# A change to a kernel

A Trainium2 kernel in Tile. Each change is traced through the code before it is run; then its result is given, and at the end why.

## The inputs

From the reference program:

~~~python
D_MODEL = 1024
BATCH = 1
SEQ = 2048
DEPTH = 1
DEC_BATCH = 8
DEC_SEQ = 8
PAST_LEN = 16384
PAGE_SIZE = 128
N_HEADS = 16
N_KV_HEADS = 4
HEAD_DIM = 64
KV_GROUP = N_HEADS // N_KV_HEADS
ATTN_WIDTH = N_HEADS * HEAD_DIM
KV_WIDTH = N_KV_HEADS * HEAD_DIM
WINDOW = 128
W_BUF = min(WINDOW, PAST_LEN)
ROPE_DIM = HEAD_DIM // 4
ROPE_THETA = 500000.0
SSD_WIDTH = 2 * D_MODEL
SSD_HEAD_DIM = 64
SSD_HEADS = SSD_WIDTH // SSD_HEAD_DIM
SSD_GROUPS = 4
SSD_HPG = SSD_HEADS // SSD_GROUPS
D_STATE = 128
CONV_WIDTH = 4
CONV_DIM = SSD_WIDTH + 2 * SSD_GROUPS * D_STATE
SSD_CHUNK = 128
N_BRANCH = 2
EPS = 1e-6
OFF_Q = ATTN_WIDTH
OFF_K = OFF_Q + KV_WIDTH
OFF_V = OFF_K + KV_WIDTH
OFF_ZA = OFF_V + ATTN_WIDTH
OFF_ZS = OFF_ZA + SSD_WIDTH
OFF_XBC = OFF_ZS + CONV_DIM
OFF_DT = OFF_XBC + SSD_HEADS
IN_DIM = OFF_DT + N_BRANCH * D_MODEL
kernel_name = "hybrid_swa_sink_ssd_gated_step"
_first_inputs = setup_inputs
_narrow_inputs = setup_inputs
~~~

The reference program's inputs, by name, type and shape:

~~~text
x_prompt: float32 [1, 2048, 1024]
x_sample: float32 [8, 8, 1024]
cache_k: float32 [1, 8, 128, 4, 64]
cache_v: float32 [1, 8, 128, 4, 64]
state_conv: float32 [1, 8, 3, 3072]
state_ssm: float32 [1, 8, 32, 64, 128]
norm_w: float32 [1, 1024]
w_in: float32 [1, 1024, 9760]
q_norm_w: float32 [1, 64]
k_norm_w: float32 [1, 64]
sinks: float32 [1, 16]
conv_w: float32 [1, 4, 3072]
conv_b: float32 [1, 3072]
dt_bias: float32 [1, 32]
A_log: float32 [1, 32]
D_skip: float32 [1, 32]
ssd_norm_w: float32 [1, 2048]
w_attn_proj: float32 [1, 1024, 1024]
w_ssd_proj: float32 [1, 2048, 1024]
w_out: float32 [1, 1024, 1024]
~~~

## The kernel

This version passes the check below. Parts that the changes do not touch are left out, as marked.

~~~python
from contextlib import ExitStack
import numpy as np
import concourse.bacc as bacc
import concourse.bass as bass
import concourse.tile as tile
from concourse import bass_utils, mybir
F32 = mybir.dt.float32
F32R = mybir.dt.float32r
AF = mybir.ActivationFunctionType
ALU = mybir.AluOpType
AX = mybir.AxisListType
PSUM = bass.MemoryType.PSUM
DRAM = bass.MemoryType.DRAM
P = 128
D = 1024
KT = D // P
TB = 512
TS = TB + 64
NT = TB // P
NH, NKV, HD, HG = 16, 4, 64, 4
EPS = 1e-6
PAST = 16384
ROPE = 16
OFF_K, OFF_V, OFF_ZA, OFF_ZS = 1024, 1280, 1536, 2560
OFF_X = 4608
OFF_B = OFF_X + 2048
OFF_C = OFF_B + 512
OFF_DT = 7680
OFF_GA = OFF_DT + 32
OFF_GS = OFF_GA + D
CONV_DIM = 3072
NEG = -3.0e38
SPLIT3 = ((0, 0), (0, 1), (1, 0))
C_ID, C_TRI, C_MASK = 0, 128, 256
C_TRIS, C_BLK, C_OH, C_MSK_S = 512, 640, 768, 776
C_END = 912
C_HALF = C_END
# ... lines 38 to 54 left out
    key = np.arange(136) - P
# ... lines 56 to 59 left out
    def rope(pos):
        ang = (pos.astype(np.float32)[:, None] * inv[None, :]).astype(np.float32).astype(np.float64)
        cs, sn = np.cos(ang), np.sin(ang)
        return np.concatenate([cs, cs, np.ones((len(pos), HD - ROPE)), -sn, sn], 1).astype(np.float32)
# ... lines 64 to 66 left out
def build(tc, nc, a, o, seq, phases=("T1", "S", "T2"), dbg=None):
    NB = seq // TB
    V, A, G, PE, SY = nc.vector, nc.scalar, nc.gpsimd, nc.tensor, nc.sync
    top = ExitStack()
    w_in = a["w_in"][0]
    dram = top.enter_context(tc.tile_pool(name="dram", bufs=1, space=DRAM))
    const = top.enter_context(tc.tile_pool(name="const", bufs=1))
    def dt_(name, shape, dtype=F32):
        return dram.tile(shape, dtype, name=name, tag=name)
    def ct_(name, shape, dtype=F32):
        return const.tile(shape, dtype, name=name, tag=name)
# ... lines 78 to 93 left out
    def dump(name, t):
        if dbg is not None and name in dbg:
            SY.dma_start(dbg[name], t)
# ... lines 97 to 122 left out
    wrow = ct_("wrow", [P, 2, 80])
    hs = ct_("hs", [P, KT, 64])
    dts = ct_("dts", [P, 32])
    wraw_p = top.enter_context(tc.tile_pool(name="wraw", bufs=2))
    cur = {}
    def split(hi, lo, src, **kw):
        A.copy(hi, src)
        V.tensor_tensor(lo, src, hi.bitcast(F32), ALU.subtract)
    def wtile(parts, width=256):
        raw = wraw_p.tile([P, KT, 256], F32, name="raw", tag="raw")
        for c, src in parts:
            n = src.shape[1]
            SY.dma_start(raw[:, :, c : c + n], src.rearrange("(k p) c -> p k c", p=P))
        hl = cur["whl"].tile([P, 2, KT, cur["w"]], F32R, name="whl", tag="whl")
        return raw, hl
    def wload(parts):
        raw, hl = wtile(parts)
        split(hl[:, 0, :, :256], hl[:, 1, :, :256], raw)
        return raw, hl
    def proj_cm(ps, hl, c0, hT, first=True, last=True):
        n = len(hT) * 3
        i = 0
        for k, ht in enumerate(hT):
            for x, y in SPLIT3:
                PE.matmul(
                    ps, hl[:, x, k, c0 : c0 + P], ht[:, y, :],
                    start=first and i == 0, stop=last and i == n - 1,
                )
                i += 1
    def proj_w(pool, hl, c0, hT, smp):
        halves = ((0, TS // 2), (TS // 2, TS // 2)) if smp else ((0, TB),)
        out = [(pool.tile([P, TB], F32, name="mm", tag="mm")[:, :n], lo, n) for lo, n in halves]
        i = 0
        for k, ht in enumerate(hT):
            for x, y in SPLIT3:
                for ps, lo, n in out:
                    PE.matmul(
                        ps, hl[:, x, k, c0 : c0 + P], ht[:, y, lo : lo + n],
                        start=i == 0, stop=i == 3 * len(hT) - 1,
                    )
                i += 1
        return out
    def proj_tm(ps, hl, n, hT, tt, m=P):
        i = 0
        for k, ht in enumerate(hT):
            for x, y in SPLIT3:
                PE.matmul(
                    ps, ht[:, x, tt * P : tt * P + m], hl[:, y, k, :n],
                    start=i == 0, stop=i == 3 * len(hT) - 1,
                )
                i += 1
    def proj_s(ps, raw, hT, k0=0, views=None, first=True, last=True):
        n = raw.shape[1]
        for k in range(n):
            for half in range(2):
                rhs = raw[:, k, half * P : half * P + P] if views is None else views(k, half)
                PE.matmul(
                    ps[64 * half : 64 * half + 64], hT[:, k0 + k, :], rhs,
                    start=first and k == 0, stop=last and k == n - 1,
                )
    def rpow(dst, src, scale, eps, tmp):
        G.tensor_scalar(tmp, src, scale, eps, ALU.mult, ALU.add)
        G.tensor_tensor(dst, tmp, mhalf[: dst.shape[0], : dst.shape[1]], ALU.pow)
    def init2():
        SY.dma_start(cst[:, C_MASK:], a["consts"][:, C_MASK:C_END])
        SY.dma_start(sink, a["sinks"][0].partition_broadcast(P))
        V.tensor_scalar(nsink, sink, -1.0, None, ALU.mult)
        for i, nm in enumerate(("q_norm_w", "k_norm_w")):
            w = a[nm][0]
            SY.dma_start(wrow[:, i, :64], w.partition_broadcast(P))
            SY.dma_start(wrow[:, i, 64:72], w[8:16].partition_broadcast(P))
            SY.dma_start(wrow[:, i, 72:80], w[0:8].partition_broadcast(P))
        V.tensor_scalar(wrow[:, 0], wrow[:, 0], 0.125, None, ALU.mult)
    def late(dst, src):
        tc.keep_in_program_order(SY.dma_start(dst, src))
    def init3(xp, trp):
        rows = xp.tile([P, 2, P], F32, name="rows3", tag="xt")
# ... lines 200 to 202 left out
        ips = trp.tile([P, 256], F32, name="tr", tag="tr")
# ... lines 204 to 215 left out
        for hl in range(2):
            late(Dcol[64 * hl : 64 * hl + 64], dv[hl].partition_broadcast(64))
    def norm_x(xt, jp, nwb, n=P):
        st = jp.tile([P, 3], F32, name="rs", tag="rs", bufs=2)[:n]
        junk = jp.tile([P, D], mybir.dt.bfloat16, name="junk", tag="junk")
        A.activation(junk[:n], xt, AF.Square, accum_out=st[:, 0:1])
        rpow(st[:, 2:3], st[:, 0:1], 1.0 / D, EPS, st[:, 1:2])
        if nwb is None:
            V.tensor_scalar(xt, xt, st[:, 2:3], None, ALU.mult)
        else:
            V.scalar_tensor_tensor(out=xt, in0=xt, scalar=st[:, 2:3], in1=nwb[:n], op0=ALU.mult, op1=ALU.mult)
    def prep_first(xp, jp, zap, trp):
        rows = jp.tile([KT, P], F32, name="rows", tag="rows")
        zz = zap.tile([P, HG, TB], F32, name="zs", tag="zs").rearrange("p (i c) t -> p i (c t)", i=2)
        xts = [xp.tile([P, D], F32, name="xt", tag="xt") if tt < 2 else zz[:, tt - 2] for tt in range(NT)]
# ... lines 231 to 233 left out
        ips = trp.tile([P, KT], F32, name="tr", tag="tr")
        PE.transpose(ips, rows, ident[:KT, :KT])
        nw = jp.tile([P, KT], F32, name="nw", tag="nw")
# ... lines 237 to 240 left out
        for k in range(KT):
            tp = trp.tile([P, TB], F32, name="tr", tag="tr")
            for tt in range(NT):
                PE.transpose(tp[:, tt * P : (tt + 1) * P], xts[tt][:, k * P : (k + 1) * P], ident)
            ht = cur["h"].tile([P, 2, TB], F32R, name="hT", tag="hT")
# ... lines 246 to 253 left out
    def prep_h(b, xp, jp, trp, nwb):
        for tt in range(NT):
            ts = slice(tt * P, (tt + 1) * P)
            xt = xp.tile([P, D], F32, name="xt", tag="xt")
            SY.dma_start(xt, a["x_prompt"][0, b * TB + tt * P : b * TB + (tt + 1) * P, :])
            norm_x(xt, jp, nwb)
            for kh in range(2):
                tp = trp.tile([P, 4, P], F32, name="tr", tag="tr")
# ... lines 262 to 264 left out
                st = xp.tile([P, 2, 4, P], F32R, name="hst", tag="hst", bufs=2)
# ... lines 266 to 268 left out
    def prep_s(xp, jp, trp, nwb):
        xsm = xp.tile([64, D], F32, name="xsm", tag="xt")
        SY.dma_start(xsm, a["x_sample"].rearrange("b t d -> (b t) d"))
        norm_x(xsm, jp, nwb, 64)
        tp = trp.tile([P, KT, 64], F32, name="tr", tag="tr")
        for k in range(KT):
            PE.transpose(tp[:, k], xsm[:, k * P : (k + 1) * P], ident[:64, :64])
        V.tensor_copy(hs, tp)
    def load_h(b, smp):
        hT = []
        for k in range(KT):
            ht = cur["h"].tile([P, 2, cur["hw"]], F32R, name="hT", tag="hT")
            SY.dma_start(ht[:, :, :TB].bitcast(F32), h_d[b][k // 4][:, k % 4])
            if smp:
                split(ht[:, 0, TB:], ht[:, 1, TB:], hs[:, k])
            hT.append(ht)
        return hT
    def za_parts(pair, hgp):
        c = OFF_ZA + pair * 512 + hgp * P
        return [(kvl * P, w_in[:, c + kvl * 256 : c + kvl * 256 + P]) for kvl in range(2)]
    def norm_rope(wk, ps, rows, n, tab, qi, nt):
        w = n * HD
        sq = wk.tile([P, TB], F32, name="sq", tag="sq", bufs=1)
        A.activation(sq[:rows, :w], ps, AF.Square)
        r = wk.tile([P, 16], F32, name="r", tag="r")
        r2 = wk.tile([P, 16], F32, name="r2", tag="r2")
        V.tensor_reduce(r[:rows, :n], sq[:rows, :w].rearrange("p (a b) -> p a b", b=HD), AX.X, ALU.add)
        rpow(r[:rows, :n], r[:rows, :n], 1.0 / HD, EPS, r2[:rows, :n])
        qn = wk.tile([P, 8, HD], F32, name="qn", tag="qn", bufs=1)
# ... lines 298 to 301 left out
        qr = wk.tile([P, 8, HD], F32, name="qr", tag="qr")
# ... lines 303 to 305 left out
        def tb(x0, x1):
            return tab[:, :, qi, x0:x1].unsqueeze(2).to_broadcast([rows, nt, h, x1 - x0])
        G.tensor_tensor(r4, q4, tb(0, 64), ALU.mult)
        t16 = wk.tile([P, 8, ROPE], F32, name="t16", tag="t16")
# ... lines 310 to 314 left out
    def masked_max(s, mx, i, sc, msk, rows):
        V.tensor_tensor_reduce(
            out=s[:rows, i, : sc.shape[1]], in0=sc, in1=msk, scale=1.0, scalar=NEG,
            op0=ALU.add, op1=ALU.max, accum_out=mx[:rows, i : i + 1],
        )
    def softmax(wk, s, mx, width, nsk, sk, n):
        ng = wk.tile([P, 4], F32, name="ng", tag="ng")
        V.scalar_tensor_tensor(out=ng[:, :n], in0=mx[:, :n], scalar=-1.0, in1=nsk, op0=ALU.mult, op1=ALU.min)
        es_ = wk.tile([P, 4], F32, name="es", tag="es")
        V.tensor_tensor(es_[:, :n], sk, ng[:, :n], ALU.add)
        A.activation(es_[:, :n], es_[:, :n], AF.Exp)
        den = wk.tile([P, 4], F32, name="den", tag="den")
# ... lines 327 to 334 left out
    def phase_t1():
        with ExitStack() as es:
            def pool(name, bufs, **kw):
                return es.enter_context(tc.tile_pool(name=name, bufs=bufs, reuse_waits="tile", **kw))
# ... lines 339 to 353 left out
            raw_dt = one.tile([P, KT, 32], F32, name="raw_dt")
            sb = min(2, NB - 1)
            KTT = kvp.tile([P, 2, NKV, 5 * P], F32R, name="KTT")
            vT = kvp.tile([P, 5, 256], F32, name="vT")
            def sample_cols(raw, dst):
                pss = mmp.tile([P, P], F32, name="mm", tag="mm")
                proj_s(pss, raw, hs)
                zt = wk.tile([P, P], F32, name="zt", tag="zt", bufs=1)
                V.tensor_copy(zt, pss)
                for d, src in dst(zt):
                    SY.dma_start(d, src)
            def za_tile(b, pair, hgp, hT, zs):
                raw, hl = wtile(za_parts(pair, hgp))
                r5 = raw.rearrange("p k (v h d) -> p k v h d", v=2, h=2)
                for hgl in range(2):
                    ov = [hl[:, i, :, hgl * P : hgl * P + P].rearrange("p k (v d) -> p k v d", v=2) for i in range(2)]
                    split(ov[0], ov[1], r5[:, :, :, hgl, :])
                for hgl in range(2):
                    ps = mmp.tile([P, TB], F32, name="mm", tag="mm")
                    proj_cm(ps, hl, hgl * P, hT)
                    th = wk.tile([P, TB], F32, name="th", tag="th", bufs=1)
                    A.activation(th, ps, AF.Tanh, scale=0.5)
                    V.scalar_tensor_tensor(
                        out=zs[:, 2 * hgp + hgl], in0=th, scalar=1.0, in1=ps, op0=ALU.add, op1=ALU.mult
                    )
                if b == sb:
                    pss = mmp.tile([P, P], F32, name="mm", tag="mm")
                    proj_s(pss, raw, hs, views=lambda k, half: r5[:, k, :, half, :])
                    zt = wk.tile([P, P], F32, name="zt", tag="zt", bufs=1)
                    V.tensor_copy(zt, pss)
                    tp = trp.tile([P, P], F32, name="tr", tag="tr")
                    PE.transpose(tp, zt, ident)
                    A.activation(zt, tp, AF.Tanh, scale=0.5)
                    V.scalar_tensor_tensor(out=zt, in0=zt, scalar=1.0, in1=tp, op0=ALU.add, op1=ALU.mult)
                    ct = pair * 4 + hgp * 2
                    SY.dma_start(zss_d[:, ct : ct + 2].rearrange("p c t -> p (c t)"), zt)
            def k_tile(b, hT, tab):
                raw, hl = wload([(0, w_in[:, OFF_K : OFF_K + 256])])
                if b > 0:
                    G.tensor_copy(KTT[:, :, :, 0:P], KTT[:, :, :, 4 * P :].bitcast(F32))
                for tp2 in range(2):
                    ps = mmp.tile([P, TB], F32, name="mm", tag="mm")
                    for j in range(2):
                        proj_tm(ps[:, j * 256 : (j + 1) * 256], hl, 256, hT, 2 * tp2 + j)
                    kr = norm_rope(wk, ps, P, 8, tab[:, 2 * tp2 : 2 * tp2 + 2], 1, 2)
                    if b == NB - 1 and tp2 == 1:
                        SY.dma_start(o["k_win_p"], kr[:, 4:].rearrange("p h d -> p (h d)"))
                    for j in range(2):
                        tt = 2 * tp2 + j
                        kd = wk.tile([P, NKV, 2, HD], F32, name="kd", tag="kd", bufs=1)
                        G.tensor_copy(kd, kr[:, 4 * j : 4 * j + 4].unsqueeze(2).to_broadcast([P, NKV, 2, HD]))
                        tr = trp.tile([P, NKV, P], F32, name="tr", tag="tr")
                        for kv in range(NKV):
                            PE.transpose(tr[:, kv], kd[:, kv].rearrange("p a d -> p (a d)"), ident)
                        ks = slice((tt + 1) * P, (tt + 2) * P)
                        A.copy(KTT[:, 0, :, ks], tr)
                        V.tensor_tensor(KTT[:, 1, :, ks], tr, KTT[:, 0, :, ks].bitcast(F32), ALU.subtract)
                if b == sb:
                    sample_cols(raw, lambda t: [(qks_d[:, 512:640], t)])
            def v_tile(b, hT):
                if b == 0:
                    SY.dma_start(raw_dt, w_in[:, OFF_DT : OFF_DT + 32].rearrange("(k p) c -> p k c", p=P))
                raw, hl = wload([(0, w_in[:, OFF_V : OFF_V + 256])])
                split(hl[:, 0, :, 256:288], hl[:, 1, :, 256:288], raw_dt)
                if b > 0:
                    G.tensor_copy(vT[:, 0], vT[:, 4])
                dtt = wk.tile([P, NT, 32], F32, name="dtt", tag="dtt", bufs=1)
                for tt in range(NT):
                    ps = mmp.tile([P, 288], F32, name="mm", tag="mm")
                    proj_tm(ps, hl, 288, hT, tt)
                    A.copy(vT[:, tt + 1], ps[:, :256])
                    V.tensor_copy(dtt[:, tt], ps[:, 256:288])
                SY.dma_start(dt_d[b], dtt)
                if b == NB - 1:
                    SY.dma_start(o["v_win_p"], vT[:, 4])
                if b == sb:
                    sample_cols(raw, lambda t: [(vn_d[:, P * f : P * f + P], t[64 * f : 64 * f + 64]) for f in range(2)])
                    psd = mmp.tile([P, 32], F32, name="mm", tag="mm")
                    for k in range(KT):
                        for f in range(2):
                            PE.matmul(psd[64 * f : 64 * f + 64], hs[:, k], raw_dt[:, k], start=k == 0, stop=k == KT - 1)
                    V.tensor_copy(dts, psd)
            def q_tile(b, kv, hT, tab):
                raw, hl = wload([(0, w_in[:, kv * 256 : kv * 256 + 256])])
                out = []
                for tp2 in range(2):
                    ps = mmp.tile([P, TB], F32, name="mm", tag="mm")
                    for j in range(2):
                        proj_tm(ps[:, j * 256 : (j + 1) * 256], hl, 256, hT, 2 * tp2 + j)
                    qr = norm_rope(wk, ps, P, 8, tab[:, 2 * tp2 : 2 * tp2 + 2], 0, 2)
                    tr = trp.tile([P, 2, 2, P], F32, name="tr", tag="tr")
                    for j in range(2):
                        for h in range(2):
                            src = qr[:, 4 * j + 2 * h : 4 * j + 2 * h + 2].rearrange("p a d -> p (a d)")
                            PE.transpose(tr[:, j, h], src, ident)
                    qT = qtp.tile([P, 2, HG, P], F32R, name="qT", tag="qT")
                    qv = qT.rearrange("p j (h a) t -> p a j h t", a=2)
                    for a in range(2):
                        ra, rb = slice(64 * a, 64 * a + 64), slice(64 - 64 * a, 128 - 64 * a)
                        A.copy(qv[ra, a], tr[ra])
                        V.tensor_tensor(qv[rb, a], tr[ra], qv[ra, a].bitcast(F32), ALU.subtract)
                    out += [qT[:, j] for j in range(2)]
                if b == sb:
                    sample_cols(raw, lambda t: [(qks_d[:, P * kv : P * kv + P], t)])
                return out
            def attn_unit(b, pair, tt, qTs, zs):
# ... lines 460 to 463 left out
                po = trp.tile([P, HG, P], F32, name="tr", tag="tr")
                for kvl in range(2):
                    kv = 2 * pair + kvl
                    s = sp.tile([P, HG, P], F32, name="s", tag="s")
                    mx = smp.tile([P, HG], F32, name="mx", tag="mx")
                    for hh in range(2):
                        sc = scp.tile([P, 2, 256], F32, name="sc", tag="sc")
# ... lines 471 to 486 left out
                    PT = ptp.tile([P, 2, HG, P], F32, name="PT", tag="PT")
                    tr = trp.tile([P, HG, P], F32, name="tr", tag="tr")
# ... lines 489 to 498 left out
                for w in ws:
                    for kvl in range(2):
# ... lines 501 to 505 left out
                        if w == ws[0] and kvl == 0:
                            tc.add_manual_dep(
# ... lines 508 to 514 left out
            nwb = one.tile([P, D], F32, name="nwb")
            halves = one.tile([P, 2, P], F32, name="halves")
            def tables(b):
# ... lines 518 to 521 left out
                tab0 = wk.tile([P, NT, 80], F32, name="tab0", tag="tab0", bufs=1)
                SY.dma_start(tab0, a["rope_p"][b * TB : (b + 1) * TB].rearrange("(t p) c -> p t c", p=P))
                tab = wk.tile([P, NT, 2, 80], F32, name="tab", tag="tab", bufs=1)
# ... lines 525 to 530 left out
            for b in range(NB):
# ... lines 532 to 534 left out
                for pair in range(2):
                    zs = zap.tile([P, HG, TB], F32, name="zs", tag="zs")
# ... lines 537 to 554 left out
    def phase_sa(oas):
        with ExitStack() as es:
            def pool(name, bufs, **kw):
                return es.enter_context(tc.tile_pool(name=name, bufs=bufs, reuse_waits="tile", **kw))
# ... lines 559 to 563 left out
            qks = one.tile([P, 10, HD], F32, name="qks")
            SY.dma_start(qks.rearrange("p h d -> p (h d)"), qks_d)
            zss = one.tile([P, 8, 64], F32, name="zss")
            SY.dma_start(zss, zss_d)
            tab0 = one.tile([P, 80], F32, name="tab0s")
            SY.dma_start(tab0, a["rope_s"])
            tabs = one.tile([P, 1, 2, 80], F32, name="tabs")
            V.tensor_tensor(tabs[:, 0], tab0.unsqueeze(1).to_broadcast([P, 2, 80]), wrow, ALU.mult)
            q = norm_rope(wk, qks[:, :8].rearrange("p h d -> p (h d)"), P, 8, tabs, 0, 1)
            QS = one.tile([64, NKV, 8, HG, 8], F32, name="QS")
            for jj in range(2):
                tr = trp.tile([64, 4, P], F32, name="tr", tag="tr")
# ... lines 576 to 589 left out
            KN = one.tile([64, NKV, 64], F32, name="KN")
            tr = trp.tile([64, 2, P], F32, name="tr", tag="tr")
# ... lines 592 to 597 left out
            po = op.tile([P, 2, 8, 32], F32, name="po", tag="po")
            for b in range(8):
                ck = wk.tile([P, 256], F32, name="ck", tag="ck")
                cv = wk.tile([P, 256], F32, name="cv", tag="cv")
                SY.dma_start(ck, a["cache_k"][0, b].rearrange("j h d -> j (h d)"))
                vn = wk.tile([8, 256], F32, name="vn", tag="vn")
                SY.dma_start(vn, vn_d[8 * b : 8 * b + 8])
                SY.dma_start(cv, a["cache_v"][0, b].rearrange("j h d -> j (h d)"))
                tr = trp.tile([64, NKV, P], F32, name="tr", tag="tr")
                for kv in range(NKV):
                    PE.transpose(tr[:, kv], ck[:, kv * HD : (kv + 1) * HD], ident)
                KC = wk.tile([64, NKV, P], F32, name="KC", tag="KC", bufs=1)
                A.copy(KC, tr)
                sc = scp.tile([P, 136], F32, name="sc", tag="sc")
# ... lines 612 to 618 left out
                s = wk.tile([P, 1, 136], F32, name="ss", tag="ss")
                mx = wk.tile([P, 4], F32, name="mx", tag="mx")
                masked_max(s, mx, 0, sc, maskS, P)
                softmax(wk, s, mx, 136, nsinkS, sinkS, 1)
                tr = trp.tile([P, 256], F32, name="tr", tag="tr")
                PE.transpose(tr[:, :P], s[:, 0, :P], ident)
                PE.transpose(tr[:8, P:], s[:, 0, P:], ident)
                PT = wk.tile([P, P], F32, name="PTs", tag="PTs")
                PTn = wk.tile([8, P], F32, name="PTn", tag="PTn")
# ... lines 628 to 641 left out
    def softplus(dst, raw, bias, rows, shape, tp, tag):
        def t(n):
            return tp.tile([rows] + shape, F32, name=n, tag=tag + n, bufs=1)
# ... lines 645 to 659 left out
    def phase_s():
        with ExitStack() as es:
            def pool(name, bufs, **kw):
                return es.enter_context(tc.tile_pool(name=name, bufs=bufs, reuse_waits="tile", **kw))
# ... lines 664 to 676 left out
            H = [pst.tile([P, 512], F32, name=f"H{g}") for g in range(4)]
            carry = pst.tile([P, 3, 24], F32, name="carry")
            V.memset(carry, 0.0)
            sb = 0
            def prompt_pieces(pieces, smp_out):
                if len(pieces) == 1:
                    return pieces
                (p0, l0, n0), (p1, l1, n1) = pieces
                V.tensor_copy(smp_out, p1[:, TB - l1 :])
                return [(p0, l0, n0), (p1[:, : TB - l1], l1, TB - l1)]
            def conv_tile(pieces, ct, out):
                raw = cp.tile([P, TB + 3], F32, name="cr", tag="cr")
                G.tensor_copy(raw[:, 0:3], carry[:, :, ct])
                acc = cp.tile([P, TB], F32, name="acc", tag="acc")
# ... lines 691 to 700 left out
                th = cp.tile([P, TB], F32, name="th", tag="th")
                A.activation(th, acc, AF.Tanh)
                V.scalar_tensor_tensor(out=out, in0=th, scalar=1.0, in1=acc, op0=ALU.add, op1=ALU.mult)
            def sample_tile(smp):
                return cp.tile([P, 2, 64], F32, name="smp", tag="smp", bufs=1) if smp else [None, None]
            def dt_block(b):
                sh = [NT, 32]
                dt = dp.tile([P] + sh, F32, name="dt", tag="dt")
                SY.dma_start(dt, dt_d[b])
                softplus(dt, dt, dtb_bc.unsqueeze(1).to_broadcast([P] + sh), P, sh, dp, "sp")
                dA = dp.tile([P] + sh, F32, name="dA", tag="dA", bufs=1)
                V.tensor_tensor(dA, dt, A_bc.unsqueeze(1).to_broadcast([P] + sh), ALU.mult)
                dA2 = dA.rearrange("p c h -> p (c h)")
                ps = trp.tile([P, 3, P], F32, name="tr", tag="tr")
                PE.matmul(ps[:, 0], tri, dA2, start=True, stop=True)
                PE.matmul(ps[:, 1], ones, dA2, start=True, stop=True)
                PE.matmul(ps[:, 2], dA2, tri, start=True, stop=True)
                acs = dp.tile([P, P], F32, name="acs", tag="acs")
                V.tensor_copy(acs, ps[:, 0])
                at = dp.tile([P, P], F32, name="at", tag="at", bufs=1)
                V.tensor_copy(at, ps[:, 2])
                SY.dma_start(ac_d[b], at)
                dec = dp.tile([P, P], F32, name="dec", tag="dec")
                A.activation(dec, ps[:, 1], AF.Exp)
                wd = dp.tile([P, P], F32, name="wd", tag="wd")
# ... lines 726 to 729 left out
            def proj_group(b, g, hT):
                xcp = xcps[(4 * b + g) % 2]
                xT = xcp.tile([P, 4, TB], F32, name="xT", tag="xT")
                BT = xcp.tile([P, TB], F32, name="BT", tag="BT")
                CT = xcp.tile([P, TB], F32, name="CT", tag="CT")
                zs = xcp.tile([P, 4, TB], F32, name="zs", tag="zs")
                cb, cc = OFF_B + P * g, OFF_C + P * g
                smp = b == sb
                _, hl = wload([(0, w_in[:, cb : cb + P]), (P, w_in[:, cc : cc + P])])
                st = sample_tile(smp)
                for i, (ct, out) in enumerate(((16 + g, BT), (20 + g, CT))):
                    pcs = prompt_pieces(proj_w(mmp, hl, i * P, hT, smp), st[:, i] if smp else None)
                    conv_tile(pcs, ct, out)
                    if smp:
                        SY.dma_start(xs_d[:, ct], st[:, i])
                for i in range(2):
                    c = 512 * g + 256 * i
                    _, hl = wload([(0, w_in[:, OFF_X + c : OFF_X + c + 256])])
                    st = sample_tile(smp)
                    for j in range(2):
                        pcs = prompt_pieces(proj_w(mmp, hl, j * P, hT, smp), st[:, j] if smp else None)
                        conv_tile(pcs, 4 * g + 2 * i + j, xT[:, 2 * i + j])
                    if smp:
                        SY.dma_start(xs_d[:, 4 * g + 2 * i : 4 * g + 2 * i + 2], st)
                for i in range(2):
                    c = 512 * g + 256 * i
                    _, hl = wload([(0, w_in[:, OFF_ZS + c : OFF_ZS + c + 256])])
                    st = sample_tile(smp)
                    for j in range(2):
                        th = cp.tile([P, TB], F32, name="th", tag="th")
                        for ps, lo, n in prompt_pieces(proj_w(mmp, hl, j * P, hT, smp), st[:, j] if smp else None):
                            A.activation(th[:, lo : lo + n], ps, AF.Tanh, scale=0.5)
                            V.scalar_tensor_tensor(
# ... lines 763 to 768 left out
            def ssd_group(b, g, xT, BT, CT, zs, dt, acs, dec, wd):
                tr = trp.tile([P, NT, P], F32, name="tr", tag="tr")
                for c in range(NT):
                    PE.transpose(tr[:, c], BT[:, c * P : (c + 1) * P], ident)
                Bt = ck.tile([P, 2, NT, P], F32R, name="Bt", tag="Bt", bufs=1)
                split(Bt[:, 0], Bt[:, 1], tr)
                pcb = trp.tile([P, NT, P], F32, name="tr", tag="tr")
                for c in range(NT):
                    sl = slice(c * P, (c + 1) * P)
                    PE.matmul(pcb[:, c], BT[:, sl], CT[:, sl], start=True, stop=True)
                cbm = ck.tile([P, NT, P], F32, name="cbm", tag="cbm")
                V.tensor_tensor(cbm, pcb, tri.unsqueeze(1).to_broadcast([P, NT, P]), ALU.mult)
                for c in range(NT):
# ... lines 782 to 784 left out
                    AB = lp.tile([P, 8, P], F32, name="AB", tag="AB")
                    SY.dma_start(AB.rearrange("p h l -> p (h l)"), ac_d[b][hc].rearrange("h l -> (h l)").partition_broadcast(P))
                    L = lp.tile([P, 8, P], F32, name="L", tag="L")
# ... lines 788 to 791 left out
                    if not first:
                        EB = lp.tile([P, 4, P], F32, name="EB", tag="EB")
# ... lines 794 to 797 left out
                        po = yop.tile([P, 4, P], F32, name="po", tag="po")
# ... lines 799 to 801 left out
                    tr = trp.tile([P, 8, 64], F32, name="tr", tag="tr")
                    for i in range(4):
                        PE.transpose(tr[:, 2 * i : 2 * i + 2].rearrange("p h d -> p (h d)"), xT[:, i, sl], ident)
                    dx = ck.tile([P, 8, 64], F32, name="dx", tag="dx")
                    wx = ck.tile([P, 8, 64], F32, name="wx", tag="wx", bufs=1)
                    V.tensor_tensor(dx, tr, dt[:, hc].unsqueeze(2).to_broadcast([P, 8, 64]), ALU.mult)
                    V.tensor_tensor(wx, tr, wd[:, hc].unsqueeze(2).to_broadcast([P, 8, 64]), ALU.mult)
                    py = yp.tile([P, 4, P], F32, name="py", tag="py")
# ... lines 810 to 812 left out
                    ws = ck.tile([P, 2, 8, 64], F32R, name="ws", tag="ws", bufs=1)
                    A.copy(ws[:, 0], wx)
                    G.tensor_tensor(ws[:, 1], wx, ws[:, 0].bitcast(F32), ALU.subtract)
                    pst_ = stp.tile([P, 8, 64], F32, name="st", tag="st")
# ... lines 817 to 821 left out
                    else:
                        hd = ck.tile([P, 8, 64], F32, name="hd", tag="hd", bufs=1)
# ... lines 824 to 835 left out
                thl = sqp.tile([P, 2, TB], F32R, name="thl", tag="thl")
                V.tensor_copy(thl[:, 0], xT[:, 0])
                V.tensor_tensor(thl[:, 1], xT[:, 0], thl[:, 0].bitcast(F32), ALU.subtract)
                pss = stp.tile([32, TB], F32, name="st", tag="st")
                for i in range(2):
                    PE.matmul(pss, onesr, thl[:, i], start=i == 0, stop=i == 1)
                sm = sqp.tile([1, TB], F32, name="sm", tag="sm")
                A.copy(sm, pss[:1])
                SY.dma_start(ss_d[b][g], sm)
            def stats(b, g):
                r = dp.tile([P, 4], F32, name="sr", tag="sr")
                SY.dma_start(r, ss_d[b][g].rearrange("o (p c) -> p (o c)", c=4))
                r2 = dp.tile([P, 4], F32, name="sr2", tag="sr2")
                rpow(r, r, 1.0 / 512, 4 * EPS, r2)
                SY.dma_start(rs_d[b][g].rearrange("(p c) -> p c", c=4), r)
# ... lines 851 to 860 left out
            for g in range(4):
                tr = trp.tile([P, 4, P], F32, name="tr", tag="tr")
                for i in range(4):
                    PE.transpose(tr[:, i], H[g][:, i * P : (i + 1) * P], ident)
                so = ck.tile([P, 4, P], F32, name="so", tag="dx")
                A.copy(so, tr)
                SY.dma_start(o["ssm_p"][8 * g : 8 * g + 8].rearrange("(i l) p n -> (l p) i n", l=2), so)
            tr = trp.tile([72, P], F32, name="tr", tag="tr")
            PE.transpose(tr, carry.rearrange("p k c -> p (k c)"), ident)
            co = ck.tile([72, P], F32, name="co", tag="co")
            V.tensor_copy(co, tr)
            SY.dma_start(o["conv_p"].rearrange("k (c p) -> (k c) p", p=P), co)
    def phase_ss(vss):
        with ExitStack() as es:
            def pool(name, bufs, **kw):
                return es.enter_context(tc.tile_pool(name=name, bufs=bufs, reuse_waits="tile", **kw))
# ... lines 877 to 881 left out
            dt = c1.tile([P, 32], F32, name="dt")
            softplus(dt, dts, dtb_bc, P, [32], c1, "sps")
            dA = c1.tile([P, 32], F32, name="dA")
            V.tensor_tensor(dA, dt, A_bc, ALU.mult)
            dAp = c1.tile([64, 2, 16], F32, name="dAp")
            V.tensor_copy(dAp, dA[:64].rearrange("p (c l) -> p l c", l=2))
            ps = trp.tile([P, 4, 64], F32, name="tr", tag="tr")
# ... lines 889 to 892 left out
            acs = c1.tile([P, 32], F32, name="acs")
            V.tensor_copy(acs, ps[:, 0, :32])
            acs2 = c1.tile([P, 16], F32, name="acs2")
# ... lines 896 to 898 left out
            at = c1.tile([32, 64], F32, name="at")
            V.tensor_copy(at, ps[:32, 2])
            SY.dma_start(acs_d, at)
            de = c1.tile([32, 8], F32, name="de")
            A.activation(de, ps[:32, 3, :8], AF.Exp)
            SY.dma_start(dec_d, de)
            dec = c1.tile([P, 16, 8], F32, name="dec")
# ... lines 906 to 910 left out
            r = c1.tile([64, 4], F32, name="r")
            wd = c1.tile([P, 32], F32, name="wd")
# ... lines 913 to 915 left out
            for g in range(4):
                cols = [512 * g + P * i for i in range(4)] + [2048 + P * g, 2560 + P * g]
                sct = wk.tile([24, 6, P], F32, name="sct", tag="a")
                xst = wk.tile([P, 6, 64], F32, name="xst", tag="b")
                zst = wk.tile([P, 4, 64], F32, name="zst", tag="f")
# ... lines 921 to 926 left out
                pad = wk.tile([P, 6, 8, 11], F32, name="pad", tag="c")
                tr = trp.tile([P, 6, 24], F32, name="tr", tag="tr")
# ... lines 929 to 932 left out
                tl = wk.tile([P, 6, 24], F32, name="tl", tag="e")
                V.tensor_copy(tl.rearrange("p i (b k) -> p i b k", b=8), pad[:, :, :, 8:11])
                cso = wk.tile([24, 6, P], F32, name="cso", tag="a")
                for lo, n in ((0, 4), (4, 2)):
                    tr = trp.tile([24, 4, P], F32, name="tr", tag="tr")
# ... lines 938 to 943 left out
                acc = wk.tile([P, 6, 64], F32, name="acc", tag="d")
# ... lines 945 to 952 left out
                th = wk.tile([P, 6, 64], F32, name="th", tag="e")
                A.activation(th, acc, AF.Tanh)
                xc = wk.tile([P, 6, 2, 64], F32, name="xc", tag="xc", bufs=1)
                for f in range(2):
                    V.scalar_tensor_tensor(out=xc[:, :, f], in0=th, scalar=1.0, in1=acc, op0=ALU.add, op1=ALU.mult)
                C = xc[:, 5, 0]
                zg = wk.tile([P, 4, 64], F32, name="zg", tag="zg", bufs=1)
                A.activation(zg, zst, AF.Tanh, scale=0.5)
                V.scalar_tensor_tensor(out=zg, in0=zg, scalar=1.0, in1=zst, op0=ALU.add, op1=ALU.mult)
                EB = wk.tile([P, 4, 64], F32, name="EB", tag="EB")
# ... lines 963 to 965 left out
                pcb = trp.tile([P, 64], F32, name="tr", tag="tr")
                PE.matmul(pcb, xc[:, 4].rearrange("p f t -> p (f t)"), C, start=True, stop=True)
                cbm = wk.tile([P, 64], F32, name="cbm", tag="cbm", bufs=1)
                V.tensor_tensor(cbm, pcb, triS2, ALU.mult)
                L = wk.tile([P, 4, 64], F32, name="L", tag="b")
# ... lines 971 to 975 left out
                tr = trp.tile([P, 8, 64], F32, name="tr", tag="tr")
# ... lines 977 to 981 left out
                dx = wk.tile([P, 4, 2, 64], F32, name="dx", tag="c")
                G.memset(dx, 0.0)
                wx = wk.tile([P, 8, 64], F32, name="wx", tag="f")
                wxs = wk.tile([P, 512], F32R, name="wxs", tag="wxs")
# ... lines 986 to 995 left out
                trb = trp.tile([P, P], F32, name="tr", tag="tr")
                PE.transpose(trb, xc[:, 4].rearrange("p f t -> p (f t)"), ident)
                Bh = wk.tile([P, P], F32R, name="Bh", tag="Bh")
                A.copy(Bh, trb)
                Bl = wk.tile([64, P], F32, name="Bl", tag="Bl")
                V.tensor_tensor(Bl, trb[:64], Bh[:64].bitcast(F32), ALU.subtract)
                py = yp.tile([P, 4, 64], F32, name="py", tag="py")
                for i in range(4):
                    PE.matmul(py[:, i], dx[:, i].rearrange("p l d -> p (l d)"), L[:, i], start=True, stop=True)
                for q in range(2):
                    bs = slice(4 * q, 4 * q + 4)
                    Beh = wk.tile([P, 4, P], F32R, name="Beh", tag="a")
                    Bel = wk.tile([64, 4, P], F32R, name="Bel", tag="AB")
# ... lines 1009 to 1011 left out
                    for i in range(4):
                        hh = slice(8 * g + 2 * i, 8 * g + 2 * i + 2)
                        h0 = wk.tile([P, 4, P], F32, name="h0", tag="h0", bufs=2)
                        SY.dma_start(h0, a["state_ssm"][0, bs, hh].rearrange("b l p n -> (l p) b n"))
                        tr = trp.tile([P, 4, P], F32, name="tr", tag="tr")
                        for b in range(4):
                            PE.transpose(tr[:, b], h0[:, b], ident)
                        if i % 2 == 0:
                            hT = wk.tile([P, 4, 2, P], F32, name="hT", tag="hTs")
                        A.copy(hT[:, :, i % 2], tr)
                        pst_ = stp.tile([P, 4, P], F32, name="st", tag="st")
# ... lines 1023 to 1029 left out
                        po = trp.tile([P, 256], F32, name="tr", tag="tr")
# ... lines 1031 to 1035 left out
                        pos = wk.tile([P, 256], F32, name="pos", tag="e")
                        A.copy(pos, po)
                        tr = trp.tile([P, 2, P], F32, name="tr", tag="tr")
# ... lines 1039 to 1043 left out
                u = wk.tile([P, 4, 64], F32, name="u", tag="d")
# ... lines 1045 to 1052 left out
                sq = wk.tile([P, 4, 64], F32, name="sq", tag="e")
                A.activation(sq, vg, AF.Square)
                prs = stp.tile([64, 1], F32, name="st", tag="st")
# ... lines 1056 to 1058 left out
            r2 = c1.tile([64, 4], F32, name="r2")
            rpow(r, r, 1.0 / 512, 4 * EPS, r2)
            SY.dma_start(rss_d, r)
            rb = wk.tile([P, 64, 4], F32, name="rb", tag="b")
# ... lines 1063 to 1067 left out
    def phase_t2():
        w_a, w_s, w_o = a["w_attn_proj"][0], a["w_ssd_proj"][0], a["w_out"][0]
        wav = w_a.rearrange("(q v h d) c -> v d q h c", q=2, v=2, h=HG)
        with ExitStack() as es:
            def pool(name, bufs, **kw):
                return es.enter_context(tc.tile_pool(name=name, bufs=bufs, reuse_waits="tile", **kw))
# ... lines 1074 to 1081 left out
            oas = one.tile([P, 8, 64], F32, name="oas")
            vss = one.tile([P, 16, 64], F32, name="vss")
            class Ring:
                def __init__(self, pools, order, first=()):
                    self.pools, self.order, self.first, self.n = pools, order, first, 0
                def tile(self, *args, **kw):
                    n, self.n = self.n, self.n + 1
                    which = self.first[n] if n < len(self.first) else self.order[n % len(self.order)]
                    return self.pools[which].tile(*args, **kw)
            mmp = Ring(mmps, (1, 0))
            op = Ring(ops, (0, 0, 1, 1, 1, 1, 1, 1, 1, 1), (0, 0) + (1,) * 16)
            def mm():
                return mmp.tile([P, TB], F32, name="mm", tag="mm")
            def wa_load(j):
                raw, hl = wtile([])
                for v in range(2):
                    for q in range(2):
                        SY.dma_start(raw[64 * v : 64 * v + 64, 4 * q : 4 * q + 4], wav[v, :, q, :, 256 * j : 256 * j + 256])
                split(hl[:, 0], hl[:, 1], raw)
                return hl
            def gate(j, off, hT, smp, ts=None, mmp=mmp):
                _, hl = wload([(0, w_in[:, off + 256 * j : off + 256 * j + 256])])
                ts_ = []
                for c in range(2):
                    t = wk.tile([P, TS], F32, name="t", tag="t") if ts is None else ts[:, c].bitcast(F32)
                    for ps, lo, n in proj_w(mmp, hl, c * P, hT, smp):
                        A.activation(t[:, lo : lo + n], ps, AF.Tanh, scale=0.5)
                    ts_.append(t)
                return ts_
            def split_load(src, smp, scale=None):
                v = ld.tile([P, TB], F32, name="v", tag="v")
                SY.dma_start(v, src)
                if scale is not None:
                    V.scalar_tensor_tensor(out=v, in0=v, scalar=scale[0], in1=scale[1], op0=ALU.mult, op1=ALU.mult)
                ot = op.tile([P, 2, TS], F32R, name="ot", tag="ot")
                split(ot[:, 0, :TB], ot[:, 1, :TB], v)
                if smp is not None:
                    split(ot[:, 0, TB:], ot[:, 1, TB:], smp)
                return ot
            order = [NB - 1] + list(range(NB - 1))
            sb = order[min(2, NB - 1)]
            def early_gates(b, hT):
                out = []
                for j in range(3 if b == order[0] else 1):
                    ts = op.tile([P, 2, TS], F32R, name="ot", tag="ot") if j else None
                    out.append(gate(j, OFF_GS, hT, b == sb, ts, mmps[0] if b == order[0] else mmp))
                return out
            for b in order:
                smp = b == sb
                W = TS if smp else TB
# ... lines 1132 to 1134 left out
                for kh in range(2):
                    os_ = []
                    for g in (2 * kh, 2 * kh + 1):
                        rb = rp.tile([P, TB], F32, name="rb", tag="rb")
# ... lines 1139 to 1145 left out
                    for j in range(4):
# ... lines 1147 to 1149 left out
                        for c in range(2):
                            pcs = proj_w(mmp, hl, c * P, os_, smp)
                            if kh == 0:
                                m = ac.tile([P, TS], F32, name="ac", tag="ac")
# ... lines 1154 to 1165 left out
                for j in range(4):
                    ts_ = gate(j, OFF_GA, hT, smp)
                    hl = wa_load(j)
                    for c in range(2):
# ... lines 1170 to 1175 left out
                        mt = op.tile([P, 2, TS], F32R, name="ot", tag="ot")
# ... lines 1177 to 1181 left out
                for j in range(4):
                    cs = slice(256 * j, 256 * j + 256)
                    _, hl = wload([(0, w_o[:, cs])])
                    for tt in range(NT + smp):
# ... lines 1186 to 1193 left out
                        x = wk.tile([P, 256], F32, name="xr", tag="xr")
                        SY.dma_start(x[:n], src)
                        y = wk.tile([P, 256], F32, name="y", tag="y")
# ... lines 1197 to 1200 left out
    cur["h"], cur["hw"] = top.enter_context(tc.tile_pool(name="h2", bufs=8, reuse_waits="tile")), TS
# ... lines 1202 to 1206 left out
NAMES = (
# ... lines 1208 to 1210 left out
def out_shapes(seq):
    return {
        "y_p": (seq, D), "y_s": (64, D), "k_win_p": (P, 256), "v_win_p": (P, 256), "conv_p": (3, CONV_DIM),
        "ssm_p": (32, 64, P), "k_win_s": (8, P, 256), "v_win_s": (8, P, 256), "conv_s": (8, 3, CONV_DIM),
        "ssm_s": (8, 32, 64, P),
    }
def kernel(**inputs):
# ... lines 1218 to 1221 left out
    a = {
        n: nc.dram_tensor(f"in_{n}_dram", v.shape, mybir.dt.from_np(v.dtype), kind="ExternalInput").ap()
# ... lines 1224 to 1226 left out
    o = {
        n: nc.dram_tensor(f"out_{i}_dram", s, F32, kind="ExternalOutput").ap() for i, (n, s) in enumerate(shapes.items())
# ... lines 1229 to 1239 left out
~~~

## The check

Each version is built for the chip and then run in the instruction-level simulator with its race detector on. The run must end, and the outputs must be finite and agree with the reference within bounds. A version can fail by a data race, a semaphore race, a deadlock, NaN or inf, wrong values, a read of memory that it has not written, or a refusal by the build. The simulator fills memory that was never written with NaN and refuses most reads of bytes that still belong to an earlier tile. Tile gives a tile its slot at its first write; tiles of one tag take their slots in the order in which the code first writes them, while other ready work may be reordered; a deadlock over slots is found when the kernel is built.

## Change 1, to the kernel above

~~~diff
--- before.py
+++ after.py
@@ -124,7 +124,7 @@
     hs = ct_("hs", [P, KT, 64])
     dts = ct_("dts", [P, 32])
     wraw_p = top.enter_context(tc.tile_pool(name="wraw", bufs=2))
-    cur = {}
+    cur, kept = {}, {}
     def split(hi, lo, src, **kw):
         A.copy(hi, src)
         V.tensor_tensor(lo, src, hi.bitcast(F32), ALU.subtract)
@@ -135,10 +135,23 @@
             SY.dma_start(raw[:, :, c : c + n], src.rearrange("(k p) c -> p k c", p=P))
         hl = cur["whl"].tile([P, 2, KT, cur["w"]], F32R, name="whl", tag="whl")
         return raw, hl
-    def wload(parts):
+    def wload(parts, key=None, keep=True):
+        if key in kept:
+            return None, reload(key)
         raw, hl = wtile(parts)
         split(hl[:, 0, :, :256], hl[:, 1, :, :256], raw)
+        if key is not None and keep:
+            store(key, hl)
         return raw, hl
+    def store(key, hl, w=256):
+        if key not in kept:
+            kept[key] = dt_("w_d" + "_".join(map(str, key)), [P, 2, KT, w]), w
+            SY.dma_start(kept[key][0], hl[:, :, :, :w].bitcast(F32))
+    def reload(key):
+        hl = cur["whl"].tile([P, 2, KT, cur["w"]], F32R, name="whl", tag="whl")
+        src, w = kept[key]
+        SY.dma_start(hl[:, :, :, :w].bitcast(F32), src)
+        return hl
     def proj_cm(ps, hl, c0, hT, first=True, last=True):
         n = len(hT) * 3
         i = 0
@@ -363,11 +376,16 @@
                 for d, src in dst(zt):
                     SY.dma_start(d, src)
             def za_tile(b, pair, hgp, hT, zs):
-                raw, hl = wtile(za_parts(pair, hgp))
-                r5 = raw.rearrange("p k (v h d) -> p k v h d", v=2, h=2)
-                for hgl in range(2):
-                    ov = [hl[:, i, :, hgl * P : hgl * P + P].rearrange("p k (v d) -> p k v d", v=2) for i in range(2)]
-                    split(ov[0], ov[1], r5[:, :, :, hgl, :])
+                key = ("za", pair, hgp)
+                if key in kept and b != sb:
+                    hl = reload(key)
+                else:
+                    raw, hl = wtile(za_parts(pair, hgp))
+                    r5 = raw.rearrange("p k (v h d) -> p k v h d", v=2, h=2)
+                    for hgl in range(2):
+                        ov = [hl[:, i, :, hgl * P : hgl * P + P].rearrange("p k (v d) -> p k v d", v=2) for i in range(2)]
+                        split(ov[0], ov[1], r5[:, :, :, hgl, :])
+                    store(key, hl)
                 for hgl in range(2):
                     ps = mmp.tile([P, TB], F32, name="mm", tag="mm")
                     proj_cm(ps, hl, hgl * P, hT)
@@ -388,7 +406,7 @@
                     ct = pair * 4 + hgp * 2
                     SY.dma_start(zss_d[:, ct : ct + 2].rearrange("p c t -> p (c t)"), zt)
             def k_tile(b, hT, tab):
-                raw, hl = wload([(0, w_in[:, OFF_K : OFF_K + 256])])
+                raw, hl = wload([(0, w_in[:, OFF_K : OFF_K + 256])], None if b == sb else ("k",))
                 if b > 0:
                     G.tensor_copy(KTT[:, :, :, 0:P], KTT[:, :, :, 4 * P :].bitcast(F32))
                 for tp2 in range(2):
@@ -413,8 +431,10 @@
             def v_tile(b, hT):
                 if b == 0:
                     SY.dma_start(raw_dt, w_in[:, OFF_DT : OFF_DT + 32].rearrange("(k p) c -> p k c", p=P))
-                raw, hl = wload([(0, w_in[:, OFF_V : OFF_V + 256])])
-                split(hl[:, 0, :, 256:288], hl[:, 1, :, 256:288], raw_dt)
+                raw, hl = wload([(0, w_in[:, OFF_V : OFF_V + 256])], None if b == sb else ("v",), keep=False)
+                if raw is not None:
+                    split(hl[:, 0, :, 256:288], hl[:, 1, :, 256:288], raw_dt)
+                    store(("v",), hl, 288)
                 if b > 0:
                     G.tensor_copy(vT[:, 0], vT[:, 4])
                 dtt = wk.tile([P, NT, 32], F32, name="dtt", tag="dtt", bufs=1)
@@ -434,7 +454,7 @@
                             PE.matmul(psd[64 * f : 64 * f + 64], hs[:, k], raw_dt[:, k], start=k == 0, stop=k == KT - 1)
                     V.tensor_copy(dts, psd)
             def q_tile(b, kv, hT, tab):
-                raw, hl = wload([(0, w_in[:, kv * 256 : kv * 256 + 256])])
+                raw, hl = wload([(0, w_in[:, kv * 256 : kv * 256 + 256])], None if b == sb else ("q", kv))
                 out = []
                 for tp2 in range(2):
                     ps = mmp.tile([P, TB], F32, name="mm", tag="mm")
@@ -735,7 +755,7 @@
                 zs = xcp.tile([P, 4, TB], F32, name="zs", tag="zs")
                 cb, cc = OFF_B + P * g, OFF_C + P * g
                 smp = b == sb
-                _, hl = wload([(0, w_in[:, cb : cb + P]), (P, w_in[:, cc : cc + P])])
+                _, hl = wload([(0, w_in[:, cb : cb + P]), (P, w_in[:, cc : cc + P])], ("bc", g))
                 st = sample_tile(smp)
                 for i, (ct, out) in enumerate(((16 + g, BT), (20 + g, CT))):
                     pcs = prompt_pieces(proj_w(mmp, hl, i * P, hT, smp), st[:, i] if smp else None)
@@ -744,7 +764,7 @@
                         SY.dma_start(xs_d[:, ct], st[:, i])
                 for i in range(2):
                     c = 512 * g + 256 * i
-                    _, hl = wload([(0, w_in[:, OFF_X + c : OFF_X + c + 256])])
+                    _, hl = wload([(0, w_in[:, OFF_X + c : OFF_X + c + 256])], ("x", g, i))
                     st = sample_tile(smp)
                     for j in range(2):
                         pcs = prompt_pieces(proj_w(mmp, hl, j * P, hT, smp), st[:, j] if smp else None)
@@ -753,7 +773,7 @@
                         SY.dma_start(xs_d[:, 4 * g + 2 * i : 4 * g + 2 * i + 2], st)
                 for i in range(2):
                     c = 512 * g + 256 * i
-                    _, hl = wload([(0, w_in[:, OFF_ZS + c : OFF_ZS + c + 256])])
+                    _, hl = wload([(0, w_in[:, OFF_ZS + c : OFF_ZS + c + 256])], ("z", g, i))
                     st = sample_tile(smp)
                     for j in range(2):
                         th = cp.tile([P, TB], F32, name="th", tag="th")
~~~

### Trace

1. Hunks in order.
- `cur, kept = {}, {}`: adds a Python dict, with no buffer.
- `wload(parts, key=None, keep=True)`: a kept key returns `(None, reload(key))`. Otherwise it loads and splits as before, then optionally stores.
- `store`: a DRAM tile `[P, 2, KT, w]` through `dt_`, and a DMA out of `hl`.
- `reload`: a tile of tag `whl`, and a DMA into its first `w` columns.
- `za_tile`: reload, or load plus `store(key, hl)`.
- `k_tile`, `q_tile`: the key is None at `b == sb`.
- `v_tile`: `keep=False`, then the dt split and `store(("v",), hl, 288)`.
- `proj_group`: keys `("bc", g)`, `("x", g, i)`, `("z", g, i)`.

2. Is None ever mistaken for a kept key? `store` runs from `wload` only under `key is not None and keep`, and its other callers pass tuples. None therefore never enters `kept`, and `wload(parts)` in T2 still takes the old path. `gate` and the `w_o` load unpack `_, hl` from it, so they are unaffected.

3. First trips of T1 with seq = 2048. NB is 4 and `sb = min(2, NB - 1)` is 2.
- At b=0, `k_tile` passes `("k",)`, which is not kept. `raw` is loaded, columns 0:256 of both halves of `hl` are split, and `store` writes 256 columns to `w_dk`.
- At b=1 the key is kept, so `raw` is None. The only later use of `raw` in `k_tile` is `sample_cols(raw, ...)` under `if b == sb`, which is false.
- At b=2 the key is None, so a fresh `raw` exists for `sample_cols`.
- At b=3 it reloads and `raw` is not used.
`q_tile` has the same shape with keys `("q", 0)` to `("q", 3)`. For NB=1, `sb` is 0, the key is None on the only trip, and `raw` exists.

4. `v_tile` has an extra piece of 32 columns. At b=0, `wload` splits 0:256 and stores nothing because `keep=False`. Then `split(hl[:, 0, :, 256:288], ...)` writes the remainder from `raw_dt`, and only afterwards does `store(("v",), hl, 288)` read 0:288. At b=1 and b=3 `reload` uses `w` = 288 from the dict, and `proj_tm(ps, hl, 288, ...)` reads exactly those columns. At b=2 `raw` is not None, so the dt split runs; `store` sees the key and does nothing. `raw_dt` is still loaded at b=0 and is read again by the `psd` matmuls at b=2. It is a `one` tile without reuse in the printed lines, so that holds.

5. `za_tile` is gated by `key in kept and b != sb`. At b=0 two splits run: hgl=0 fills columns 0:128 and hgl=1 fills 128:256. The store thus reads 256 written columns in the rearranged head order, and the reload returns that same order. `r5` is bound only in the else branch. Its use in `views=lambda k, half: r5[...]` sits under `if b == sb`, where the else branch always ran. The lambda is called inside `proj_s`, immediately.

6. Is anything unwritten read after a reload of 256 columns? In T1 the `whl` tile must reach column 288, since the passing code writes 256:288. A reload of k, q or za leaves any tail unwritten. Readers are `proj_tm(..., 256, ...)` with `hl[:, y, k, :n]`, and `proj_cm` with `c0` 0 or 128 plus P, whose last column is 255. The tail is never read, and `store` takes only `:w`. This closes.

7. Phase S, where `sb = 0`. At b=0, g=0, the bc load fills `raw` at 0:128 and 128:256, and the split and store cover all 256. The later trips reload. `proj_group` discards `raw` as `_` in all three loads, and `smp` work takes the sample columns through `proj_w` with `hT`, not through `raw`. At b=0 every key is new: 4 for bc, 8 for x and 8 for z. Keys differ by g and i, as do the `w_in` columns `OFF_B + P*g`, `OFF_C + P*g`, `OFF_X + 512g + 256i` and `OFF_ZS + 512g + 256i`; none depends on b. The tail of `proj_group` is left out.

8. Do two keys share a DRAM tag? The names are `w_dk`, `w_dv`, `w_dq_0`..`3`, `w_dza_0_0`..`w_dza_1_1`, `w_dbc_g`, `w_dx_g_i` and `w_dz_g_i`, all distinct. No name in the `dram` pool with `bufs=1` is shared among these. The printed DRAM names follow another form, such as `qks_d`. Each 256-column copy takes 128·2·8·256·4 = 2 MiB, and about 30 of them make some 60 MiB. The Trainium skill page on the architecture gives 24 GiB of HBM per core pair.

9. Is the DRAM round trip ordered? The store and the reload both issue from `SY`, and the Trainium skill page on DMA states that two DMAs on one queue are not ordered for read after write; only the completion semaphore orders them. Here the DRAM side is a pool tile held in `kept`, so the store is its tracked write and the reload its tracked read. Tile emits the wait on the store's completion. The path `h_d[b][k // 4]` in `load_h` is read by DMA in the same manner, though that alone does not close it; the tracking of the tile object does. The dependency is present because both calls use `kept[key][0]`.

10. The slot side of `whl`. The store is a new reader of `hl`, so release of that slot waits for it as well as for the matmuls. A reload's first write is a DMA instead of `A.copy` and `V.tensor_tensor`; it waits for the slot's old accessors. Could this form a cycle on SY? The store waits for the split, which waits for `raw` loads traced earlier. The reload waits for matmuls of an older tile, whose operands come from DMAs traced before it. Nothing earlier in program order waits on a later store or reload, so no cycle appears. A reload takes no `wraw` slot, which removes waits on that ring.

11. Operand legality. `hl[:, :, :, :w].bitcast(F32)` makes both sides F32, so no cast happens on an HWDGE queue. The tensor is SBUF with partitions in dim 0; the DRAM tile has the same shape. With 1024-byte runs there are 128·16 = 2048 runs over 16 engines, about 128 each. The bits written by `split` into F32R come back unchanged, so `SPLIT3` products keep their values. The matmul then reads F32R that was filled by a DMA through a F32 view; `load_h` fills `ht` by the same form and feeds `proj_cm`.

12. Neighbours of removed work. With a reload, `A.copy` and the subtract on V disappear, and their waits guarded only `raw`, `raw_dt` (in `v_tile`) and `hl`. Matmuls now depend on the reload DMA instead. `attn_unit` has a manual dependency whose endpoints are left out; nothing printed ties it to a weight split. Lines 537 to 554, which call the tiles, are left out too.

13. Weighing. No step found a fault. The riskiest new access is the reload of `("v",)` at b=1: it needs the 288 columns complete and landed. It is closed by `store(("v",), hl, 288)` after the dt split, and by the tracked DRAM tile in `kept[key][0]`. The next riskiest is use of a None `raw`, closed by `None if b == sb` beside `if b == sb`. The forecast is that this version passes, with remaining doubt in the unprinted callers and the size of DRAM scratch.

Verdict before the run: it passes the check (chance of passing: 88 in 100).

### Result

The version passed the check. It also gave the right result on a Trainium2 chip.

## Why change 1 passed

A near version read memory that it had not written, or went out of bounds:

~~~text
RuntimeError: Attempt to read data for sbuf tensor whl_327 (id: 50) accessed memory that's partially uninitialized
~~~

From that version to this one:

~~~diff
--- before.py
+++ after.py
@@ -144,11 +144,12 @@
             store(key, hl)
         return raw, hl
-    def store(key, hl):
+    def store(key, hl, w=256):
         if key not in kept:
-            kept[key] = dt_("w_d" + "_".join(map(str, key)), [P, 2, KT, cur["w"]])
-            SY.dma_start(kept[key], hl.bitcast(F32))
+            kept[key] = dt_("w_d" + "_".join(map(str, key)), [P, 2, KT, w]), w
+            SY.dma_start(kept[key][0], hl[:, :, :, :w].bitcast(F32))
     def reload(key):
         hl = cur["whl"].tile([P, 2, KT, cur["w"]], F32R, name="whl", tag="whl")
-        SY.dma_start(hl.bitcast(F32), kept[key])
+        src, w = kept[key]
+        SY.dma_start(hl[:, :, :, :w].bitcast(F32), src)
         return hl
     def proj_cm(ps, hl, c0, hT, first=True, last=True):
@@ -434,5 +435,5 @@
                 if raw is not None:
                     split(hl[:, 0, :, 256:288], hl[:, 1, :, 256:288], raw_dt)
-                    store(("v",), hl)
+                    store(("v",), hl, 288)
                 if b > 0:
                     G.tensor_copy(vT[:, 0], vT[:, 4])
~~~

The easiest place to break is the width of the saved copy. A T1 `whl` tile must reach column 288, because `v_tile` splits into `256:288`, while the k, q and za splits fill only columns 0 to 255. The store is a new reader of that tile. `SY.dma_start(kept[key][0], hl[:, :, :, :w].bitcast(F32))` with default `w=256` keeps it within the written columns, and `store(("v",), hl, 288)` runs after the split from `raw_dt`, so v carries all 288.

The near version copied `hl.bitcast(F32)` at width `cur["w"]`. A T1 store after a k, q or za split then reads at least 32 unwritten columns (exactly 32 if the T1 width is 288) in each of the 2·KT = 16 rows that the tile holds per partition. This matches "accessed memory that's partially uninitialized" on `whl_327`. The message does not name the instruction; likely it is the first such store in T1. The deciding rule is the checker's: a DMA's read of never-written SBUF is refused.

The other risks close too. `raw` is None only when a kept key is passed, and k, v and q pass None at `b == sb`, while `za_tile` reloads only if `b != sb`. Store and reload share the tile `kept[key][0]`, so Tile orders them.

The trace in hindsight. The forecast was right. Step 6 decided it, asking whether the tail past 256 is ever read and answering with "`store` takes only `:w`"; step 4 supplied the 288-column case. The recount agrees: 29 keys of 256 columns plus v make 30 copies, 2 MiB each for the 256-column ones, and the 2048 runs of a k, q or za copy over 16 engines give 128 each. The T1 tile width in step 6 was inferred, since the pool line is not printed. Steps 7 and 12 noted left-out lines in `proj_group`, `attn_unit` and the calling loop. The result settles those doubts, the DRAM space and the absence of a slot cycle for this build; the chip run gave the right result as well.

To carry over. When a change adds a whole-tile copy of a tile shared by loads of different widths, compare the columns each path writes with the columns the new copy reads, and check that the widest case is stored only after its last piece is written.
